# A change to a kernel

A Trainium2 kernel in raw Bass. Each change is traced through the code before it is run; then its result is given, and at the end why.

## The inputs

From the reference program:

~~~python
D_MODEL = 1024
BATCH = 1
SEQ = 256
DEPTH = 2
N_CONV_LAYERS = DEPTH // 2
N_ATTN_LAYERS = DEPTH - N_CONV_LAYERS
CONV_WIDTH = 3
HEAD_DIM = 64
N_HEADS = D_MODEL // HEAD_DIM
BRANCHES = ((128, 1), (512, 4), (2048, 16))
N_BRANCHES = len(BRANCHES)
Q_WIDTH = N_BRANCHES * N_HEADS * HEAD_DIM
D_FF = -(-8 * D_MODEL // (3 * 256)) * 256
ROPE_THETA = 10000.0
RMS_EPS = 1e-6
NEG_INF = -1e30
DEPTH_2 = 1
ATTN_HEADS = 8
HEAD_DIM_2 = D_MODEL // 16
ATTN_WIDTH = ATTN_HEADS * HEAD_DIM_2
ROPE_DIM = HEAD_DIM_2 // 4
ROPE_THETA_2 = 500000.0
MOBA_BLOCK = 256
MOBA_TOP_K = 3
QUERY_CHUNK = 64
POOL_WINDOWS = (2, 4, 8, 16)
POOL_GROUPS = len(POOL_WINDOWS)
POOL_WIDTH = D_MODEL // 2
POOL_GROUP_DIM = POOL_WIDTH // POOL_GROUPS
N_BRANCHES_2 = 2
IN_WIDTH = 3 * ATTN_WIDTH + POOL_WIDTH + N_BRANCHES_2 * D_MODEL
D_FF_2 = 2816
EPS = 1e-6
NEG_INF_2 = -1e30
_drawn_inputs = setup_inputs
def setup_inputs(seed=0):
    out = dict(first_inputs(seed))
    for name, value in second_inputs(seed + 1).items():
        if name != "x":
            out[name + "_2"] = value
    return out
def setup_inputs(seed=0):
    import zlib
    import numpy as np
    out = dict(_drawn_inputs(seed))
    spreads = {}
    factors = {'norm_mix_g_2': 8.0,
     'b_gate_2': 6.418,
     'q_norm_g_2': 8.0,
     'k_norm_g_2': 8.0,
     'pool_scale_2': 2.897,
     'norm_ffn_g_2': 7.173,
     'conv_b_2': 7.83}
    for name, (base, spread) in spreads.items():
        noise = np.random.default_rng([zlib.crc32(name.encode()), seed]).standard_normal(out[name].shape)
        drawn = base * np.exp(spread * noise) if base else spread * noise
        out[name] = __import__('jax').numpy.asarray(drawn.astype(out[name].dtype))
    for name, factor in factors.items():
        out[name] = (out[name] * factor).astype(out[name].dtype)
    return out
~~~

## The kernel

This version passes the check below. Parts that the changes do not touch are left out, as marked.

~~~python
from contextlib import ExitStack
import numpy as np
import concourse.bass as bass
from concourse import mybir
F32 = mybir.dt.float32
F32R = mybir.dt.float32r
BF16 = mybir.dt.bfloat16
I32 = mybir.dt.int32
ALU = mybir.AluOpType
ACT = mybir.ActivationFunctionType
AX = mybir.AxisListType
ds = bass.ds
P = 128
# ... lines 14 to 55 left out
def build(nc, a, out):
# ... lines 57 to 59 left out
    with ctx:
# ... lines 61 to 94 left out
        ones = at("ones", [P, P], F32)
# ... lines 96 to 151 left out
        ps = ctx.enter_context(nc.psum_tensor("ps", [P, 8, 512], F32))
# ... lines 153 to 224 left out
        turned_in = sem("turned_in")
# ... lines 226 to 236 left out
        norm_hi = sem("norm_hi")
# ... lines 238 to 308 left out
        after = {"conv_out": 1, "down0": 2, "w_o": 3, "down1": 4, "w_out2": 5, "down2": 6}
# ... lines 310 to 418 left out
        def _(sp):
# ... lines 420 to 478 left out
        def _(pe):
# ... lines 480 to 502 left out
            def feature_major_first(ph, j, hi, lo, bi):
# ... lines 504 to 506 left out
                for part in range(2):
                    k0, k1 = ph.part(j, part)
                    pe.wait_ge(hi_ready, ph.n2(j, 0) + part + 1)
                    for k in range(k0, k1):
                        pe.wait_ge(norm_hi, norm_count(bi, 0, 0, k))
                        for m, (c, o) in enumerate(outs):
                            nc.tensor.matmul(o, wh[:, k, c], hi[:, k, :], start=(k == 0 and m == 0), stop=False,
                                             skip_group_check=True)
                    for k in range(k0, k1):
                        pe.wait_ge(norm_split, norm_count(bi, 0, 0, k))
                        for c, o in outs:
                            nc.tensor.matmul(o, wh[:, k, c], lo[:, k, :], start=False, stop=False, skip_group_check=True)
                    pe.wait_ge(lo_ready, ph.n2(j, 0) + part + 1)
                    for k in range(k0, k1):
                        for c, o in outs:
                            ins = nc.tensor.matmul(o, wl[:, k, c], hi[:, k, :], start=False, stop=(k == KD - 1),
                                                   skip_group_check=True)
                ins.then_inc(product_done, 1)
            def feature_major_second(ph, j, hi, lo):
# ... lines 526 to 528 left out
                for part in range(2):
                    k0, k1 = ph.part(j, part)
                    pe.wait_ge(hi_ready, ph.n2(j, 0) + part + 1)
                    for k in range(k0, k1):
                        for m, (c, o) in enumerate(outs):
                            nc.tensor.matmul(o, wh[:, k, c], hi[:, k, :], start=(k == 0 and m == 0), stop=False,
                                             skip_group_check=True)
                            nc.tensor.matmul(o, wh[:, k, c], lo[:, k, :], start=False, stop=False, skip_group_check=True)
                pe.wait_ge(lo_ready, ph.n2(j, 0) + 2)
                for k in range(KD):
                    for c, o in outs:
                        ins = nc.tensor.matmul(o, wl[:, k, c], hi[:, k, :], start=False, stop=(k == KD - 1),
                                               skip_group_check=True)
                ins.then_inc(product_done, 1)
            def feature_part(ph, j, hi, lo, bi, k0, k1):
                s = (ph.n0 + j) % 4
                wh, wl = slot(w_hi, s, ph), slot(w_lo, s, ph)
                for k in range(k0, k1):
                    pe.wait_ge(norm_split, norm_count(bi, 0, 0, k))
                    for m in range(2):
                        c, o = slice(m * P, (m + 1) * P), ps[:, s, m * T:(m + 1) * T]
                        flags = dict(stop=(k == KD - 1), skip_group_check=True)
# ... lines 551 to 554 left out
            def tokens(ph, j, t, ks, bank, hi, lo, k0=0, first=False, last=False, tile=None):
# ... lines 556 to 558 left out
                for k in ks:
# ... lines 560 to 563 left out
                    flags = dict(stop=(last and k == ks[-1]), skip_group_check=True)
# ... lines 565 to 568 left out
            def tokens_high(ph, j, t, ks, bank, hi, bi, k0=0):
# ... lines 570 to 572 left out
                for k in ks:
                    pe.wait_ge(norm_hi, norm_count(bi, t, 0, k0 + k))
                    nc.tensor.matmul(o, hi[:, k0 + k, tok(t)], wh[:, k, :], start=(k0 + k == 0), stop=False,
                                     skip_group_check=True)
                    nc.tensor.matmul(o, hi[:, k0 + k, tok(t)], wl[:, k, :], start=False, stop=False,
                                     skip_group_check=True)
            def tokens_hi_weights(ph, j, t, ks, bank, hi, lo, bi, r, k0=0, between=None):
                wh, o = slot(w_hi, (ph.n0 + j) % 4, ph, j % 4), ps[:, bank, 0:ph.cols]
                pe.wait_ge(hi_ready, ph.n2(j, 0) + 2)
                for k in ks:
                    pe.wait_ge(norm_hi, norm_count(bi, t, r, k0 + k))
                    nc.tensor.matmul(o, hi[:, k0 + k, tok(t)], wh[:, k, :], start=(k0 + k == 0), stop=False,
                                     skip_group_check=True)
                if between:
                    between()
                for k in ks:
                    pe.wait_ge(norm_split, norm_count(bi, t, r, k0 + k))
                    nc.tensor.matmul(o, lo[:, k0 + k, tok(t)], wh[:, k, :], start=False, stop=False,
                                     skip_group_check=True)
            def tokens_lo_weights(ph, j, t, ks, bank, hi, k0=0):
                wl, o = slot(w_lo, (ph.n0 + j) % 4, ph, j % 4), ps[:, bank, 0:ph.cols]
                pe.wait_ge(lo_ready, ph.n2(j, 0) + 2)
                for k in ks:
                    ins = nc.tensor.matmul(o, hi[:, k0 + k, tok(t)], wl[:, k, :], start=False, stop=(k == ks[-1]),
                                           skip_group_check=True)
                return ins
            def tokens_low(ph, j, t, ks, bank, lo, bi, k0=0):
                s = (ph.n0 + j) % 4
                wh = slot(w_hi, s, ph, j % 4)
                o = ps[:, bank, 0:ph.cols]
                for k in ks:
                    pe.wait_ge(norm_split, norm_count(bi, t, 0, k0 + k))
                    ins = nc.tensor.matmul(o, lo[:, k0 + k, tok(t)], wh[:, k, :], start=False, stop=(k0 + k == KD - 1),
                                           skip_group_check=True)
                return ins
            def turn_x(bi, t, half):
                pe.wait_ge(h_set, h_count(bi, t, half))
                bank = TURN_BANK[bi][t][half]
                for k in range(4):
                    c = half * 512 + k * P
                    ins = nc.tensor.transpose(ps[:, bank, k * P:(k + 1) * P], h[:, t, c:c + P], ident[:])
                ins.then_inc(x_turned, 1)
            def turn_x_pairs(bi, half):
                pe.wait_ge(h_set, h_count(bi, 1, half))
                for k in range(4):
                    for t in range(2):
                        c, c0 = half * 512 + k * P, k % 2 * T + t * P
                        ins = nc.tensor.transpose(ps[:, PAIR_TURN[bi][half][k // 2], c0:c0 + P], h[:, t, c:c + P],
                                                  ident[:])
                ins.then_inc(x_turned, 1)
            def row(bi):
                pe.wait_ge(consts_set, 1)
                pe.wait_ge(diag_set, ROW_INDEX[bi] + 1)
                for t in range(2):
                    ins = nc.tensor.matmul(ps[:, ROW_BANK[bi], t * P:(t + 1) * P], ones[:], diag[bi][:, t, :], start=True,
                                           stop=True, skip_group_check=True)
                ins.then_inc(row_done, 1)
            def turn_pair(ph, u, p, guard=True):
                pe.wait_ge(mid_done, 2 * u + (2 * pair0[ph.name] + 2))
                if guard:
                    pe.wait_ge(mid_split, u + (unit0[ph.name] - 1))
                for m in range(2):
                    for t in range(2):
                        c0 = m * T + t * P
                        ins = nc.tensor.transpose(ps[:, 4 + p, c0:c0 + P], mid_t[:, p, t, m * P:(m + 1) * P], ident[:])
                ins.then_inc(act_turned, 1)
            def token_major(ph, j, t, bank, hi, lo, signal=0, tile=None, done=product_done, parity=False):
                s = (ph.n0 + j) % 4
                wh, wl = slot(w_hi, s, ph), slot(w_lo, s, ph)
                o = ps[:, bank, 0:384]
                for k in range(KD):
                    if tile:
                        tile(k)
                    if parity:
                        high, low = by_parity(hi[:, k, :])[:, t, :], by_parity(lo[:, k, :])[:, t, :]
                    else:
                        high, low = hi[:, k, tok(t)], lo[:, k, tok(t)]
                    nc.tensor.matmul(o, high, wh[:, k, :], start=(k == 0), stop=False)
                    nc.tensor.matmul(o, high, wl[:, k, :], start=False, stop=False)
                    ins = nc.tensor.matmul(o, low, wh[:, k, :], start=False, stop=(k == KD - 1))
                if signal:
                    ins.then_inc(done, signal)
            def tile_in(bi, t, r):
                return lambda k: pe.wait_ge(norm_split, norm_count(bi, t, r, k))
            def turn_vectors(g, bank):
                n, c = sum(r for _, r in VECS[g]), sum(r for q in VECS[:g] for _, r in q)
                return nc.tensor.transpose(ps[:, bank, c:c + n], vec_rows[0:n, g, :], ident[0:n, 0:n])
            pe.wait_ge(consts_set, 1)
            for _ in range(8):
                nc.tensor.matmul(ps[:, 7, 0:P], ones[:], ones[:], start=True, stop=True, skip_group_check=True)
            pe.wait_ge(ident_in, 16)
            for k in range(KD):
                if k % 4 == 0:
                    pe.wait_ge(x_in if k == 0 else x_rest_in, 2 * 16)
                for t in range(2):
                    c = (k % 2 * 2 + t) * P
                    ins = nc.tensor.transpose(ps[:, 4 + k // 2, c:c + P], h[:, t, k * P:(k + 1) * P], ident[:])
                if k % 2 == 1:
                    ins.then_inc(turned_in, 1)
# ... lines 672 to 677 stand in the diff
                        for qt in range(kt, 2):
                            s0 = g * P if qt == 0 else n * P + g * 256 + kt * P
                            d0 = at_ + (g * 256 + qt * P if kt == 0 else n * 256 + g * P)
                            ins = nc.tensor.transpose(flat[:, d0:d0 + P], src[:, s0:s0 + P], ident[:])
                ins.then_inc(prob_turned, 1)
            def turn_parity():
                pe.wait_ge(col_set, 2 * 2 + 2)
                for t in range(2):
                    for c in range(2):
                        ins = nc.tensor.matmul(ps[t * HD:t * HD + HD, 7, T + c:T + c + 1], by_parity(ident[:])[:, c, :], rcol[:, t:t + 1],
                                               start=True, stop=True, skip_group_check=True)
                ins.then_inc(parity_turned, 1)
            def feature_tile(ph, j, g, bank, both):
                s = (ph.n0 + j) % 4
                wh, wl = slot(w_hi, s, ph), slot(w_lo, s, ph)
                c, o = tok(g), ps[:, bank, :].rearrange("p (w t) -> p w t", w=2)
                for k in range(KD):
                    x = both[:, :, k * T:(k + 1) * T]
                    nc.tensor.matmul(o, wh[:, k, c], x, start=(k == 0), stop=False, skip_group_check=True)
                    ins = nc.tensor.matmul(o[:, 0, :], wl[:, k, c], x[:, 0, :], start=False, stop=(k == KD - 1),
                                           skip_group_check=True)
                return ins
            def attn_step(i, project, attend):
                ph, q = by_name["qkv"], i - 1
                first = isinstance(i, int) and i == 0
                tail = isinstance(i, int) and i == 8
                second = isinstance(i, int) and i == 1
                banks = TILE_BANK_0
                def score():
                    if isinstance(i, int) and i == 1:
                        pe.wait_ge(v_stored, 1)
                    pe.wait_ge(roped, q * 3 + 3)
                    for qt in range(2):
                        for g in range(3):
                            k = slice(0, T) if g == 0 else tok(qt)
                            for hh in range(2):
                                f = slice(hh * HD, (hh + 1) * HD)
                                o0 = S_AT + hh * 1024 + qt * 512 + (0, 256, 384)[g]
                                ins = nc.tensor.matmul(flat[:, o0:o0 + k.stop - k.start], qkT[f, g, tok(qt)], qkT[f, 3 + g, k],
                                                       start=True, stop=True, skip_group_check=True)
                                if (qt, g) == (1, 2):
                                    ins.then_inc(scored, 1)
                def turn_p():
                    pe.wait_ge(max_set, q * 2 + 2)
                    if not (isinstance(i, int) and i == 1):
                        pe.wait_ge(o_stored, q)
                    for hh in range(2):
                        pe.wait_ge(prob_set, q * 2 + (hh + 1))
                        for qt in range(2):
                            for block in range(4):
                                s0, d0 = hh * 1024 + qt * 512 + block * P, S_AT + hh * 1024 + block * T + qt * P
                                ins = nc.tensor.transpose(flat[:, d0:d0 + P], prob[:, s0:s0 + P], ident[:])
                    ins.then_inc(prob_turned, 1)
                def value(q):
                    pe.wait_ge(prob_stored, q + 1)
                    pe.wait_ge(v_stored, q + 1)
                    for g in range(3):
                        for kt in range(2):
                            for hh in range(2):
                                f = slice(hh * HD, (hh + 1) * HD)
                                p0 = hh * 1024 + ((kt * T) if g == 0 else (g + 1) * T + kt * P)
                                o0 = O_AT if g == 0 else O_AT + kt * P
                                w = T if g == 0 else P
                                ins = nc.tensor.matmul(flat[f, o0:o0 + w], v_tok[:, kt, g * P + hh * HD:g * P + (hh + 1) * HD],
                                                       prob[:, p0:p0 + w], start=(g == 0 and kt == 0), stop=(g == 2),
                                                       skip_group_check=True)
                    ins.then_inc(head_done, 1)
                def turn_raw(w):
                    pe.wait_ge(raw_copied, 3 + w)
                    for t in range(2):
                        for g in range(3):
                            c = (w * 3 + g) * T + t * P
                            ins = nc.tensor.transpose(flat[:, c:c + P], qk_raw[:, 2 * w + t, g * P:(g + 1) * P], ident[:])
                    ins.then_inc(qk_turned, 1)
                def project_tile(m):
                    j, g, bank = m // 3, m % 3, m % 3
                    if g == 0:
                        ready(ph, j, i, bank=False)
                    if m >= 3:
                        pe.wait_ge(qk_summed_up, i * 6 + (m - 8))
# ... lines 758 to 835 left out
            def pair_scores(r):
                if r > 0:
                    pe.wait_ge(prob_stored, PAIRS + 2 * r)
                for qt in range(2):
                    c, w = tok(qt), P * (qt + 1)
                    for hh in range(2):
                        f = slice(hh * HD, (hh + 1) * HD)
                        ins = nc.tensor.matmul(ps[:, PAIR_S[hh], qt * P:qt * P + w], qk2[f, 0, r, c], qk2[f, 1, r, 0:w],
                                               start=True, stop=True, skip_group_check=True)
# ... lines 845 to 850 left out
            def pair_values(r):
# ... lines 852 to 854 left out
                for kt in range(2):
                    for hh in range(2):
                        f = slice(hh * HD, (hh + 1) * HD)
                        ins = nc.tensor.matmul(ps[f, PAIR_O, kt * P:T], v2[:, kt, r, f],
                                               probT2[:, hh, kt * T:kt * T + T - kt * P], start=(kt == 0),
                                               stop=(kt == 1), skip_group_check=True)
# ... lines 861 to 1092 left out
        def _(act):
# ... lines 1094 to 1508 left out
        def _(dve):
# ... lines 1510 to 1588 left out
            n_first = sum(n for _, n in VECS[0])
            n_vec = sum(n for g in VECS for _, n in g)
# ... lines 1591 to 2045 left out
        def _(pool):
            step = Chain(pool, p_seq)
            nc.gpsimd.memset(ones[:], 1.0).then_inc(consts_set, 1)
# ... lines 2049 to 2150 left out
~~~

## The check

Each version is built for the chip and then run in the instruction-level simulator with its race detector on. The run must end, and the outputs must be finite and agree with the reference within bounds. A version can fail by a data race, a semaphore race, a deadlock, NaN or inf, wrong values, a read of memory that it has not written, or a refusal by the build. The simulator fills memory that was never written with NaN and refuses most reads of bytes that still belong to an earlier tile. The race detector takes semaphore waits and drains, with what follows from them, as order. Queue order serves between TensorE's matmuls and transposes, except in the row-tile case below; on another engine it does not order a compute instruction's write after an earlier compute instruction's read, whatever the distance. It also counts as data races, when nothing orders them, two engines on one PSUM bank and 32-partition quadrant, reads included; two matmuls from different row tiles of one tiling mode into one bank and quadrant; and two Pool instructions in which different Q7 cores both read or both write the same 16 partitions, the cores being counted from each operand's start partition. A wait on an engine's compute instruction covers its earlier compute instructions. Most reads of SBUF or PSUM bytes last written under another tensor's name are refused, padding included.

## Change 1, to the kernel above

~~~diff
--- before.py
+++ after.py
@@ -672,6 +672,8 @@
                 if k == 1:
                     pe.wait_ge(gain_in, len(VECS[0]) * 16)
                     turn_vectors(0, 3).then_inc(turned_in, 1)
+            for _ in range(7):
+                nc.tensor.matmul(ps[:, 2, 0:P], ones[:], ones[:], start=True, stop=True, skip_group_check=True)
             def turn_probs(src, at_, n):
                 for kt in range(2):
                     for g in range(n):
~~~

### Trace

1. The diff has one hunk. After the `for k in range(KD)` prologue of transposes in the PE program, seven matmuls are added: output `ps[:, 2, 0:P]` (bank 2, all 128 partitions, columns 0 to 127), operands `ones[:]` and `ones[:]`, `start=True, stop=True`. No wait and no `then_inc` is added. Semaphores, tags and shapes elsewhere are unchanged.

2. Are the operands legal and written? `ones` is `at("ones", [P, P], F32)`, 128 by 128 fp32 in SBUF. Pool writes it with `nc.gpsimd.memset(ones[:], 1.0).then_inc(consts_set, 1)`. PE executes `pe.wait_ge(consts_set, 1)` before the existing eight matmuls `nc.tensor.matmul(ps[:, 7, 0:P], ones[:], ones[:], ...)`. The new seven use the same operands and come later in the same queue, so that wait orders them after the memset. The output is 128 fp32 columns, 512 bytes, inside one 2 KiB bank. The operands are legal and written.

3. Which banks do the neighbours use? In the prologue, the transposes write `ps[:, 4 + k // 2, c:c + P]`. With KD = 1024/128 = 8: k=0,1 go to bank 4, k=2,3 to bank 5, k=4,5 to bank 6, k=6,7 to bank 7. At k=1 `turn_vectors(0, 3)` writes bank 3. Bank 2 is written by none of the printed lines before the new matmuls.

4. Who reads bank 2 while the seven run? Another engine would read bank 2 only after PE had put something there and signalled it. All PE instructions before this point are printed from `pe.wait_ge(consts_set, 1)` on: banks 7, 4, 5, 6, 7 and 3. The increments so far are `turned_in` at k=1,3,5,7 plus one for the vectors, for banks 4 to 7 and bank 3. A reader keyed on `turned_in` has data only in those banks. A reader of bank 2 needs a product from a later PE instruction, which comes after the seven in the queue; its semaphore then covers the earlier ones.

5. Could ScalarE or VectorE write bank 2 at the start, say a zeroing of PSUM? Those bodies are left out. In the printed PE code, accumulation starts with `start=(k == 0 ...)`, so no seed is needed; no printed line shows such a write.

6. Which later PE instruction writes bank 2, and does it survive the leftover 128.0 values? `feature_major_first`, `feature_major_second` and `feature_part` accumulate: `s = (ph.n0 + j) % 4` and `ps[:, s, m * T:(m + 1) * T]`, so one of them would use bank 2 only if called with s=2. The start flag is set at `k == 0 and m == 0` in the two printed in full. By the Trainium skill's PSUM page, a first matmul with that flag clears the written bits of the whole 2 KiB bank over the quadrants written, then overwrites. Here m=0 clears columns 0 to 511; m=1 without start finds clear bits and overwrites. The 128.0 values thus vanish, including in columns 256 to 511, which the seven never touch. `token_major` uses `start=(k == 0)` too.

7. Could a later group rely on bank 2 having been started before the seven? No accumulation group in bank 2 is open at that point: step 3 lists the preceding writes, and none is there. The seven neither clear a live partial sum nor land between a start and its continuation.

8. Row tiles: `ones[:]` spans 128 rows and the identity transposes of `h` span 128. `turn_vectors` contracts over n rows, `ident[0:n, 0:n]`, in bank 3, a different bank. Between TensorE instructions queue order serves; no row-tile clash on bank 2 follows. The final `turn_parity` uses bank 7.

9. Semaphore counts: the seven increment nothing, so `turned_in`, `product_done` and the rest keep their totals. No wait is added, so no new deadlock. A reader of bank 7 or bank 4 is released by the earlier transposes' own increments; the seven touch neither bank, so no collision with those evacuations arises.

10. Does the transposed input change? VectorE or ScalarE evacuates banks 4 to 7 and 3 while the seven run in bank 2, which is a different bank. Values 128.0 are finite and are overwritten before any read keyed on a product.

11. The riskiest access is the new write to bank 2 beside evacuations on the other engines. What closes it is that `ps[:, 4 + k // 2, ...]` and `turn_vectors(0, 3)` keep those evacuations in banks 3 to 7, and the `start` flag of the first real group clears bank 2. The left-out engine bodies are the only remaining doubt. The forecast is a pass, with the extra matmuls serving as array warm-up.

Verdict before the run: it passes the check (chance of passing: 93 in 100).

### Result

The version passed the check. It also gave the right result on a Trainium2 chip.

## Why change 1 passed

A near version failed with a data race:

~~~text
PsumBankConflict: PSUM bank conflict (core 0): Activation READ(ps) and the earlier PE WRITE(ps) both use PSUM bank 7, partitions 0-31, and nothing orders them: the earlier instruction is PE instruction #32 and engine Activation is only synchronized with PE instructions through #25.
Prior Instruction I-995 :  PE Matmult out=[dt.float32@ps_set+3584:[[4096, 128], [1, 128]]] in=[dt.float32@ones_64_set:[[128, 128], [1, 128]], dt.float32@ones_64_set:[[128, 128], [1, 128]]] start_tensor_calc=True stop_tensor_calc=True tile_size=(128, 128) tile_position=(0, 0) 
[cut]
~~~

From that version to this one:

~~~diff
--- before.py
+++ after.py
@@ -674,5 +674,5 @@
                     turn_vectors(0, 3).then_inc(turned_in, 1)
             for _ in range(7):
-                nc.tensor.matmul(ps[:, 7, 0:P], ones[:], ones[:], start=True, stop=True, skip_group_check=True)
+                nc.tensor.matmul(ps[:, 2, 0:P], ones[:], ones[:], start=True, stop=True, skip_group_check=True)
             def turn_probs(src, at_, n):
                 for kt in range(2):
~~~

The easiest break is a write into a bank that another engine is still evacuating. Before the seven matmuls, PE fills banks 4 to 7 through `ps[:, 4 + k // 2, c:c + P]` and bank 3 through `turn_vectors(0, 3)`, and releases each with `turned_in`. The added `ps[:, 2, 0:P]` stays out of all five.

The near version shows the break. It differs only in `ps[:, 7, 0:P]`, and bank 7 holds the transposes for k = 6 and 7. Counting matmuls and transposes from one, 8 warm-up matmuls, 16 transposes and one vector transpose make 25. The seven are then 26 to 32. That fits the message: Activation is synchronized through #25, while its read of `ps` meets PE write #32 in bank 7. The read is likely the copy released by the last `turned_in`; its line is left out. Nothing makes PE wait for that read.

The rule is in the message and in the Trainium skill's PSUM page: a TensorE write and another engine's read of one bank and quadrant must be ordered. The leftover 128.0 is harmless where a later group opens with `start=True`, which overwrites or clears the written bits. The passing runs agree.

The trace in hindsight. The forecast was right. Steps 3, 4 and 11 decided it: banks 3 to 7 are in use, bank 2 is not, and `turned_in` speaks only for the former. Recounted, the five increments and the k-to-bank map hold.

Step 6 is false in "in the two printed in full": `feature_major_first` and `feature_major_second` each have three lines left out, among them whatever sets `outs`, so their bank is not printed. The flag `start=(k == 0 and m == 0)` itself is quoted correctly. Step 6 is also wrong to let 128.0 values vanish from columns 256 to 511: the seven write only columns 0 to 127, so none stand there. Step 11 is loose in "clears bank 2": the flag clears the bank's written bits, not its data, as step 6 has it.

Steps 4, 5 and 10 rested on left-out Activation and Vector lines. The pass settles the doubt of step 5 for the checker: no unordered early access to bank 2 was reported. The near version's message confirms that Activation reads bank 7, as step 10 assumed.

To carry over. When filler matmuls are added after a prologue, list the PSUM banks whose results have been signalled but not yet known to be read; a filler's write into a bank and quadrant just released to another engine is unsafe unless something orders it with that engine's access, such as a wait back to TensorE. Check also that the next group in the chosen bank opens with a start flag.
